# A change to a kernel

A Trainium2 kernel in raw Bass. Each change is traced through the code before it is run; then its result is given, and at the end why.

## The inputs

From the reference program:

~~~python
D_MODEL = 1024
BATCH = 1
SEQ = 256
DEPTH = 2
N_HEADS = 8
N_KV_HEADS = 2
HEAD_DIM = 64
ATTN_WIDTH = N_HEADS * HEAD_DIM
KV_WIDTH = N_KV_HEADS * HEAD_DIM
WINDOW = 128
BLOCK = 128
ROPE_DIM = HEAD_DIM // 4
ROPE_THETA = 500000.0
CONV_WIDTH = D_MODEL - ATTN_WIDTH
CONV_K = 3
MIX_WIDTH = ATTN_WIDTH + CONV_WIDTH
IN_WIDTH = ATTN_WIDTH + 2 * KV_WIDTH + 3 * CONV_WIDTH
SPLITS = (ATTN_WIDTH, ATTN_WIDTH + KV_WIDTH, ATTN_WIDTH + 2 * KV_WIDTH,
          ATTN_WIDTH + 2 * KV_WIDTH + CONV_WIDTH, ATTN_WIDTH + 2 * KV_WIDTH + 2 * CONV_WIDTH)
N_EXPERT_GROUPS = 4
EXPERTS_PER_GROUP = 8
N_EXPERTS = N_EXPERT_GROUPS * EXPERTS_PER_GROUP
TOP_K = 2
D_EXPERT = 512
MOE_BLOCK = 256
EPS = 1e-6
NEG_INF = -1e30
N_MIXERS = 2
D_FF = 2816
POOL_WINDOWS = (2, 4, 8, 16)
N_POOL_GROUPS = 4
POOL_GROUP = D_MODEL // N_POOL_GROUPS
N_HEADS_2 = 16
HEAD_DIM_2 = D_MODEL // N_HEADS_2
N_KV_GROUPS = 4
HEADS_PER_GROUP = N_HEADS_2 // N_KV_GROUPS
ROPE_DIM_2 = HEAD_DIM_2 // 4
def setup_inputs(seed=0):
    out = dict(first_inputs(seed))
    for name, value in second_inputs(seed + 1).items():
        if name != "x":
            out[name + "_2"] = value
    return out
def setup_inputs(seed=0):
    import zlib
    import numpy as np
    out = dict(_drawn_inputs(seed))
    spreads = {}
    factors = {'attn_sink': 8.0,
     'norm_conv_out': 2.841,
     'b_router_group': 18.464,
     'b_router_expert': 14.942,
     'nsa_cmp_pos_k_2': 7.785,
     'norm_attn_out': 3.454,
     'norm_ffn': 3.694}
    for name, (base, spread) in spreads.items():
        noise = np.random.default_rng([zlib.crc32(name.encode()), seed]).standard_normal(out[name].shape)
        drawn = base * np.exp(spread * noise) if base else spread * noise
        out[name] = __import__('jax').numpy.asarray(drawn.astype(out[name].dtype))
    for name, factor in factors.items():
        out[name] = (out[name] * factor).astype(out[name].dtype)
    return out
~~~

## The kernel

This version passes the check below. Parts that the changes do not touch are left out, as marked.

~~~python
from contextlib import ExitStack
import numpy as np
import concourse.bass as bass
from concourse import mybir
F32 = mybir.dt.float32
F32R = mybir.dt.float32r
I32 = mybir.dt.int32
ALU = mybir.AluOpType
ACT = mybir.ActivationFunctionType
AX_X = mybir.AxisListType.X
P = 128
SEQ, D = 256, 1024
TT = SEQ // P
KT = D // P
EPS = 1e-6
DH = 64
# ... lines 17 to 20 left out
CAP = 64
# ... lines 22 to 24 left out
FF = 2816
NCMP = 15
ROPE = 16
THETA = 500000.0
RING = 6
# ... lines 30 to 35 stand in the diff
CONSTS = {}
_at = 0
# ... lines 38 to 42 left out
def constants():
    c = np.zeros((P, N_CONSTS), np.float32)
    def put(name, a):
        lo, hi = CONSTS[name]
# ... lines 47 to 79 left out
class Follow:
    def __init__(self, step=None):
        self.step, self.n, self.p, self.per = step, {}, None, {}
    def past(self, sem, k=1):
        self.n[sem.name] = (sem, self.n.get(sem.name, (sem, 0))[1] + k)
    def to(self, sem, k=1):
        self.past(sem, k)
        v = self.n[sem.name][1]
        if self.p is not None:
# ... lines 89 to 95 stand in the diff
    def leave(self, passes):
        got = {k: v[1] - self.was.get(k, (0, 0))[1] for k, v in self.n.items()}
# ... lines 98 to 103 left out
def build(nc, a, out, stages):
    ctx = ExitStack()
    with ctx:
        def sb(name, shape, dt=F32):
            return ctx.enter_context(nc.sbuf_tensor(name, shape, dt))
        def sem(name):
            return ctx.enter_context(nc.semaphore(name))
        PS = ctx.enter_context(nc.psum_tensor("PS", [P, 8, 512], F32))
        ring = sb("ring", [P, RING, 4096])
        x = sb("x", [P, TT, D])
        hp = sb("hp", [P, TT, D])
        hT = sb("hT", [P, KT, SEQ])
        hT_at = nc.sbuf_base - 4 * KT * SEQ
# ... lines 117 to 119 left out
        work_at = nc.sbuf_base - 4 * WORK
        split = nc.alloc_sbuf_tensor_at("split", [P, SPLIT, 2, HALF], F32R, offset=work_at)
# ... lines 122 to 127 stand in the diff
        gaT = sb("gaT", [P, 2, 4])
        gcT = sb("gcT", [P, 2, 4])
        wr = sb("wr", [P, 2, KT, NG + NE])
        rbias = sb("rbias", [P, 2, NG + NE])
        sink = sb("sink", [P, 2, 8])
# ... lines 133 to 141 left out
        def const(name, parts=P):
            lo, hi = CONSTS[name]
# ... lines 144 to 147 left out
        class Carve:
            def __init__(self, start=0):
                self.at = start
            def __call__(self, *shape):
                n = int(np.prod(shape))
                v = work[:, self.at:self.at + n]
                self.at += n
                assert self.at <= WORK, self.at
                if len(shape) == 2:
                    v = v.rearrange("p (a b) -> p a b", a=shape[0])
                if len(shape) == 3:
                    v = v.rearrange("p (a b c) -> p a b c", a=shape[0], b=shape[1])
                return v
        S = Fields()
# ... lines 162 to 167 stand in the diff
        S.dve_step = sem("dve_step")
        S.act_step = sem("act_step")
        S.x_ready = sem("x_ready")
        S.root_ready = sem("root_ready")
        S.h_ready = sem("h_ready")
        S.hT_psum = sem("hT_psum")
        S.hT_even = sem("hT_even")
        S.hT_odd = sem("hT_odd")
        S.projected = sem("projected")
        S.act_took = sem("act_took")
        S.dve_took = sem("dve_took")
        S.turned_q = sem("turned_q")
        S.q_turned_act = sem("q_turned_act")
        S.q_turned_dve = sem("q_turned_dve")
        S.scored = sem("scored")
        S.masked = sem("masked")
        S.maxed = sem("maxed")
        S.exped = sem("exped")
        S.turned = sem("turned")
        S.turned_taken = sem("turned_taken")
        S.valued = sem("valued")
        S.o_taken = sem("o_taken")
        S.conv_gain = sem("conv_gain")
        S.conv_ss = sem("conv_ss")
        S.conv_root = sem("conv_root")
        S.ya_root = sem("ya_root")
        S.ya_psum = sem("ya_psum")
        S.yaT_ready = sem("yaT_ready")
        S.half_done = sem("half_done")
        S.acc_done = sem("acc_done")
        S.routed = sem("routed")
        S.gate_e = sem("gate_e")
        S.gate_exp = sem("gate_exp")
        S.marked = sem("marked")
# ... lines 202 to 211 stand in the diff
        S.hidden = sem("hidden")
        S.hc_ready = sem("hc_ready")
        S.compressed = sem("compressed")
        S.kc_ready = sem("kc_ready")
        S.cscored = sem("cscored")
        S.csub = sem("csub")
        S.cexp = sem("cexp")
        S.p_ready = sem("p_ready")
        S.p_turned = sem("p_turned")
        S.pT_ready = sem("pT_ready")
        S.cvalued = sem("cvalued")
        S.o_first = sem("o_first")
        S.gB_loaded = [sem(f"gB_loaded{i}") for i in range(2)]
        S.loaded = [sem(f"ring_loaded{i}") for i in range(RING)]
        def expert_sems(tag, loaded=None):
            s = Fields()
            s.high_made = sem(f"high_made_{tag}")
            s.low_made = sem(f"low_made_{tag}")
# ... lines 230 to 246 left out
        M = expert_sems("moe", S.loaded)
# ... lines 248 to 267 left out
        MB = mixer_views()
        def moe_views():
# ... lines 270 to 285 left out
            b.oh1, b.oh2, b.mk = c(TT, NE), c(TT, NE), c(TT, NE)
            b.s = c(12, TT)
# ... lines 288 to 296 stand in the diff
        pool_f = work[:, 2048:4096].rearrange("p (a b) -> p a b", a=TT)
        def nsa_views():
            c = Carve()
# ... lines 300 to 324 left out
        def z_view(s, g, r, h):
            src = PS[DH * (g % 2):DH * (g % 2 + 1), s, (g // 2) * SEQ:(g // 2 + 1) * SEQ]
            src = src.rearrange("p (n j r) -> p r j n", j=8, r=2)[:, r, :, h:h + NCMP]
# ... lines 328 to 332 left out
        def nsa_units():
            return [Unit(t=t, g=g, half=g % 2, gp=g // 2, tile=4 * (g // 2), br=br, nk=t + 1,
# ... lines 335 to 340 stand in the diff
        @block.sync
        def _(sp):
# ... lines 343 to 363 stand in the diff
                return a["w_expert_" + which][l, e].rearrange("(p k) n -> p k n", k=KT)
            PAIR = (("gate", 0), ("up", 0), ("gate", 1), ("down", 0), ("up", 1), ("down", 1))
            def pair_loads(l, s, e0, wait, ff):
                for j, (which, e) in enumerate(PAIR):
                    r = (n[0] + j) % RING
                    if wait:
                        sp.wait_ge(s.low_made, ff.to(s.low_made, 2))
                    k = 4 if which == "down" else KT
                    dst = ring[:, r, :].rearrange("p (k n) -> p k n", k=k)
                    sp.dma_start(dst, expert_src(l, e0 + e, which)).then_inc(s.loaded[r], 16)
            def moe_loads(l):
# ... lines 375 to 377 left out
                per = {M.low_made: UNITS}
                with sp.Fori(1, PAIRS) as p:
                    w.enter(p, per, first=1)
# ... lines 381 to 387 stand in the diff
                sp.wait_ge(S.flag_ready, w.to(S.flag_ready))
                most = sp.value_load(flag[0:1, 0:1], min_val=0, max_val=SEQ)
                with sp.If(most > CAP):
                    sp.wait_ge(M.low_made, w.after(M.low_made, UNITS))
# ... lines 392 to 397 left out
                    sp.wait_ge(s.low_made, v.to(s.low_made, UNITS))
            def mixer_loads(l):
                wi = a["w_in"][l]
                for lo, hi, k in ((0, 512, 2), (512, 768, 1), (1280, 1792, 2), (1792, 2304, 2), (768, 1280, 2)):
# ... lines 402 to 417 stand in the diff
                    wide(wi, lo, lo + 512, S.projected, 2)
                wide(wi, 2560, 2608, S.projected, 1)
# ... lines 420 to 443 left out
        def gain_list():
            g2 = a["norm_gains_2"]
            src = {"moe0": [a["norm_ffn"][0]], "moe1": [a["norm_ffn"][1]], "final": [a["norm_final"]],
                   "ffn00": [g2[0, 1]], "pool": [a["pool_scale_2"][0], g2[0, 3]], "ffn01": [g2[0, 5]],
# ... lines 448 to 476 stand in the diff
                par(w2v[:, :, :], a["nsa_cmp_wv2_2"][0].rearrange("(c p) d -> p c d", p=P))
                for s, name in enumerate(("nsa_cmp_pos_k_2", "nsa_cmp_pos_v_2")):
# ... lines 479 to 481 left out
            for i, (st, src) in enumerate(gains):
                if i >= 2:
                    pool.wait_ge(S.x_ready, gains[i - 2][0] + 1)
                pool.dma_start(gB[:, i % 2, :], src.partition_broadcast(P)).then_inc(S.gB_loaded[i % 2], 16)
                if i + 1 < len(gains) and st < stages.index("pool") <= gains[i + 1][0] if "pool" in stages else False:
# ... lines 487 to 493 stand in the diff
            n = [0]
            def slot():
                r = n[0] % RING
                n[0] += 1
                pe.wait_ge(S.loaded[r], w.to(S.loaded[r], 16))
                return r
            def view(r, k, width):
                return ring[:, r, 0:k * width].rearrange("p (k n) -> p k n", k=k)
            def transpose_h():
# ... lines 503 to 510 left out
                pe.wait_ge(S.hT_even, w.to(S.hT_even, 2))
                pe.wait_ge(S.hT_odd, w.to(S.hT_odd, 2))
            def tokens_out(r, width, banks, offs=(0, 0), each=True):
                wv = view(r, KT, width)
# ... lines 515 to 522 left out
            def channels_out(r, banks):
                wv = view(r, KT, 512)
# ... lines 525 to 533 left out
            def attend(units, b):
                def scores(i):
# ... lines 536 to 538 left out
                    lo = DH * u.half
# ... lines 540 to 623 left out
            def experts(s, f, passes, y):
# ... lines 625 to 631 left out
                def wide_sums(e, m, u):
                    for h in range(2):
                        pe.wait_ge(s.low_made, f.to(s.low_made))
                        for k in range(4):
                            for part in range(2):
                                wv = split[:, (u + h) % SPLIT, part, :].rearrange("p (k n) -> p k n", k=4)
                                last = pe.matmul(PS[:, 4 + m, :], xs[:, e, 4 * h + k, :], wv[:, k, :],
                                                 start=(h == 0 and k == 0 and part == 0),
                                                 stop=(h == 1 and k == 3 and part == 1))
                        last.then_inc(s.half_used, 1)
# ... lines 642 to 648 left out
                def down(u):
                    for h in range(2):
                        pe.wait_ge(s.low_made, f.to(s.low_made))
                        for k in range(2):
                            for part in range(2):
                                wv = split[:, (u + h) % SPLIT, part, :].rearrange("p (k n) -> p k n", k=2)
                                for c in range(2):
                                    last = pe.matmul(PS[:, 6 + c, :], hid[:, 2 * h + k, :],
                                                     wv[:, k, c * 512:(c + 1) * 512],
                                                     start=(h == 0 and k == 0 and part == 0),
                                                     stop=(h == 1 and k == 1 and part == 1))
                        last.then_inc(s.half_used, 1)
# ... lines 661 to 672 left out
                per = {s.onehot: 1, s.x_made: 2, s.low_made: UNITS, s.onehot_g: 1, s.g_taken: 1, s.gu_taken: 4,
# ... lines 674 to 703 left out
            def moe(l):
# ... lines 705 to 724 left out
                with pe.If(most > CAP):
                    experts(OV[l], Follow(), MORE * PAIRS, gB[:, l, :])
# ... lines 727 to 778 stand in the diff
                    for t in range(TT):
# ... lines 780 to 785 left out
                pe.wait_ge(S.hT_even, w.to(S.hT_even, 2))
                pe.wait_ge(S.hT_odd, w.to(S.hT_odd, 2))
                wv = view(slot(), 8, 256)
# ... lines 789 to 796 left out
                last.then_inc(S.acc_done, 1)
            def nsa():
# ... lines 799 to 825 left out
                for s in range(2):
                    wv = view(slot(), 16, 256)
# ... lines 828 to 845 left out
                for t in range(TT):
                    for h in range(16):
                        g, r = h // 4, h % 4
                        lo = DH * (g % 2)
# ... lines 850 to 867 left out
                for m in range(2):
                    wv = view(slot(), 4, D)
                    for t in range(TT):
                        for h in range(2):
                            for k in range(4):
                                last = pe.matmul(PS[:, 2 * t + h + 4, :], hT[:, 4 * m + k, t * P:(t + 1) * P],
                                                 wv[:, k, h * 512:(h + 1) * 512],
# ... lines 875 to 883 stand in the diff
                    moe(int(name[3]))
                elif name[:3] == "ffn":
                    ffn()
# ... lines 887 to 891 left out
        def _(act):
            w = Follow(S.act_step)
            seen_x = [False]
            counted = [0]
            def copy(o, i):
                return act.activation(o, i, ACT.Copy)
# ... lines 898 to 902 left out
            def roots(o, i, width, s):
                act.activation(o, i, ACT.Sqrt, bias=epsb[:, 0:1], scale=1.0 / width).then_inc(s, 1)
            def x_now():
                if seen_x[0]:
                    act.wait_ge(S.x_ready, w.to(S.x_ready))
# ... lines 908 to 927 stand in the diff
            def post(bank):
                squares(lambda t: PS[:, bank + 2 * t:bank + 2 * t + 2, :], lambda t: hp[:, t, :].rearrange(
                    "p (a b) -> p a b", a=2), ss)
                roots(root, ss, D, S.root_ready)
            def attend(units, b, sinks):
                def take(i):
                    act.wait_ge(S.turned, w.to(S.turned))
                    nk = units[i].nk
                    copy(b.PT[i % 2][:, 0:nk, :, :].rearrange("p k r q -> p k (r q)"), PS[:, 4:4 + nk, :]) \
                        .then_inc(S.turned_taken, 1)
                for i, u in enumerate(units):
# ... lines 939 to 946 left out
                    if i:
                        take(i - 1)
# ... lines 949 to 954 stand in the diff
                    copy(MB.q[:, t, :].rearrange("p (r h d) -> p h r d", h=2, r=4),
                         PS[:, 4 + t, :].rearrange("p (h r d) -> p h r d", h=2, r=4)).then_inc(S.act_took, 1)
                act.wait_ge(S.projected, w.to(S.projected))
                copy(MB.kv.rearrange("p a b -> p (a b)"), PS[:, 6, :]).then_inc(S.act_took, 1)
# ... lines 959 to 968 left out
                copy(MB.kT[:, 0, :], PS[:, 7, 0:SEQ]).then_inc(S.q_turned_act, 1)
# ... lines 970 to 989 left out
            def experts(s, f, first, passes, y):
                def high(u):
                    r = (first + u // 2) % RING
                    if u % 2 == 0:
                        act.wait_ge(s.loaded[r], f.to(s.loaded[r], 16))
                    copy(split[:, u % SPLIT, 0, :], ring[:, r, (u % 2) * HALF:(u % 2 + 1) * HALF]) \
                        .then_inc(s.high_made, 1)
# ... lines 997 to 1000 left out
                def silu():
                    act.wait_ge(s.gu_turned, f.to(s.gu_turned))
                    act.activation(EB.sE.rearrange("p a b -> p (a b)"), PS[:, 6, 0:4 * CAP], ACT.Silu) \
                        .then_inc(s.silu_done, 1)
# ... lines 1005 to 1052 left out
                per = {s.half_used: UNITS, s.gathered: 2, s.gu_turned: 2}
# ... lines 1054 to 1059 left out
            def moe(l):
# ... lines 1061 to 1069 left out
                with act.If(most > CAP):
                    experts(OV[l], Follow(), first_slot(f"moe{l}"), MORE * PAIRS, gB[:, l, :])
            def count_loads(name):
# ... lines 1073 to 1090 stand in the diff
                norm()
                take_hT(7)
                w.past(S.acc_done)
# ... lines 1094 to 1096 left out
            def nsa():
# ... lines 1098 to 1105 left out
                for t in range(TT):
                    act.wait_ge(S.projected, w.to(S.projected))
                    copy(NB.kvc[:, t, :], PS[:, t, :]).then_inc(S.act_took, 1)
# ... lines 1109 to 1127 left out
                for br in range(2):
                    act.wait_ge(S.turned_q, w.to(S.turned_q))
                    copy(NB.kT[br].rearrange("p a b -> p (a b)"), PS[:, 2 + br, :]).then_inc(S.q_turned_act, 1)
                for s in range(2):
                    act.wait_ge(S.hidden, w.to(S.hidden))
                    act.activation(NB.hc[:, s, :], PS[:, 4 + s, 0:120], ACT.Silu).then_inc(S.hc_ready, 1)
# ... lines 1134 to 1136 left out
                for t in range(TT):
                    act.wait_ge(S.p_turned, w.to(S.p_turned))
                    copy(NB.PcT[:, t, :, :].rearrange("p a b -> p (a b)"), PS[:, 2 + t, :]).then_inc(S.pT_ready, 1)
                for t in range(TT):
                    act.wait_ge(S.cvalued, w.to(S.cvalued))
                    copy(hp[:, t, :].rearrange("p (a b) -> p a b", a=2), PS[:, 4 + 2 * t:6 + 2 * t, :]) \
                        .then_inc(S.o_first, 1)
                attend(nsa_units(), NB, False)
# ... lines 1145 to 1152 stand in the diff
                    count_loads(name)
                    moe(int(name[3]))
                    counted[0] += RING * PAIRS
# ... lines 1156 to 1162 stand in the diff
                    nsa()
        @block.vector
        def _(v):
# ... lines 1166 to 1177 left out
            def norm(permute=True, gain=None):
                v.wait_ge(S.root_ready, w.to(S.root_ready))
                reciprocal(rstd, root)
                for t in range(TT):
# ... lines 1182 to 1185 left out
                    if gain is None:
                        i = v.tensor_scalar(o, xi, rstd[:, t:t + 1], None, ALU.mult)
                    else:
# ... lines 1189 to 1204 stand in the diff
                reciprocal(rstd, root)
                for t in range(TT):
                    v.scalar_tensor_tensor(hp[:, t, :], src(t), rstd[:, t:t + 1], gain, ALU.mult, ALU.mult).then_inc(S.dve_step, 1)
                    v.wait_ge(S.dve_step, w.to(S.dve_step))
                    v.scalar_tensor_tensor(x[:, t, :], hp[:, t, :], factor, x[:, t, :], ALU.mult, ALU.add).then_inc(S.x_ready if t else S.dve_step, 1)
# ... lines 1210 to 1212 left out
            def rotate(src, dst, t, tmp):
                n = src.shape[1]
                A = tmp[:, 0:n * ROPE].rearrange("p (h c) -> p h c", c=ROPE)
                B = tmp[:, 128:128 + n * ROPE].rearrange("p (h c) -> p h c", c=ROPE)
# ... lines 1217 to 1222 left out
                v.tensor_tensor(B[:, :, H2:ROPE], src[:, :, 0:H2], table("rope_s", H2, ROPE), ALU.mult).then_inc(S.dve_step, 1)
                v.wait_ge(S.dve_step, w.to(S.dve_step))
                return v.tensor_tensor(dst[:, :, 0:ROPE], A, B, ALU.add)
            def attend(units, b, sinks, finish):
                def stats(i):
# ... lines 1228 to 1241 left out
                    else:
# ... lines 1243 to 1245 left out
                        v.tensor_scalar(st[:, 0:4], st[:, 0:4], -1.0, None, ALU.mult).then_inc(S.dve_step, 1)
# ... lines 1247 to 1262 left out
                output(len(units) - 2)
                output(len(units) - 1)
# ... lines 1265 to 1270 stand in the diff
                for t in range(TT):
                    v.wait_ge(S.act_took, w.to(S.act_took))
# ... lines 1273 to 1327 left out
                def low(u):
                    r = (first + u // 2) % RING
                    v.wait_ge(s.high_made, f.to(s.high_made))
                    v.tensor_tensor(split[:, u % SPLIT, 1, :], ring[:, r, (u % 2) * HALF:(u % 2 + 1) * HALF],
                                    split[:, u % SPLIT, 0, :], ALU.subtract).then_inc(s.low_made, 1)
# ... lines 1333 to 1400 left out
            def moe(l):
                norm(gain=gain_rows())
                take_hT(None)
                B = EB
# ... lines 1405 to 1462 left out
                experts(M, w, first_slot(f"moe{l}"), PAIRS, B.pos, B.gate).then_inc(S.moe_added, 1)
# ... lines 1464 to 1466 left out
                with v.If(most > CAP):
# ... lines 1468 to 1472 left out
                    for r in range(MORE):
                        v.tensor_copy(B.gatev[:, :, r * NE:(r + 1) * NE], B.gate[:, :, 0:NE]).then_inc(f.step, 1)
                        v.wait_ge(f.step, f.to(f.step))
                        v.tensor_scalar(B.posv[:, :, r * NE:(r + 1) * NE], B.pos[:, :, 0:NE],
                                        float(CAP * (r + 1)), None, ALU.subtract).then_inc(f.step, 1)
                        v.wait_ge(f.step, f.to(f.step))
                    experts(OV[l], f, first_slot(f"moe{l}"), MORE * PAIRS, B.posv, B.gatev).then_inc(f.step, 1)
# ... lines 1480 to 1499 stand in the diff
                norm(permute=False)
                take_hT(7)
                scale = gain_rows()
                v.wait_ge(S.acc_done, w.to(S.acc_done))
                for t in range(TT):
                    v.tensor_tensor(pool_f[:, t, :], psum_rows(0)(t), scale, ALU.mult).then_inc(S.scaled, 1)
                    v.wait_ge(S.scaled, w.to(S.scaled))
                post(lambda t: pool_f[:, t, :], 1.0)
            def nsa():
# ... lines 1509 to 1585 left out
                def finish(i, u, o, fac):
                    lo = (1 + u.br) * 16 + 4 * u.g
                    v.tensor_tensor(fac, fac, NB.gts[:, u.t, lo:lo + 4], ALU.mult).then_inc(S.dve_step, 1)
                    v.wait_ge(S.dve_step, w.to(S.dve_step))
                    tmp = NB.tmp.rearrange("p (r d) -> p r d", r=4)
                    v.tensor_tensor(tmp, o, fac.unsqueeze(2).to_broadcast([P, 4, DH]), ALU.mult).then_inc(S.o_taken, 1)
                    v.wait_ge(S.o_taken, w.to(S.o_taken))
                    dst = hp[:, u.t, u.g * 256:(u.g + 1) * 256]
# ... lines 1594 to 1603 left out
            v.memset(epsb[:, :], EPS).then_inc(S.set_up, 1)
# ... lines 1605 to 1612 stand in the diff
                    moe(int(name[3]))
                elif name == "final":
                    gain = gain_rows()
                    v.wait_ge(S.root_ready, w.to(S.root_ready))
                    reciprocal(rstd, root)
                    for t in range(TT):
                        v.scalar_tensor_tensor(x[:, t, :], x[:, t, :], rstd[:, t:t + 1], gain,
# ... lines 1620 to 1626 stand in the diff
                    nsa()
NAMES = ["x", "norm_mix", "w_in", "attn_sink", "conv_w", "norm_attn_out", "norm_conv_out", "w_out", "norm_ffn",
# ... lines 1629 to 1648 left out
~~~

## The check

Each version is built for the chip and then run in the instruction-level simulator with its race detector on. The run must end, and the outputs must be finite and agree with the reference within bounds. A version can fail by a data race, a semaphore race, a deadlock, NaN or inf, wrong values, a read of memory that it has not written, or a refusal by the build. The simulator fills memory that was never written with NaN and refuses most reads of bytes that still belong to an earlier tile.

## Change 1, to the kernel above

~~~diff
--- before.py
+++ after.py
@@ -30,6 +30,8 @@
 HALF = 2048
 SPLIT = 3
 UNITS = 2 * RING
+BLOCK = 256
+BLOCKS = FF // BLOCK
 WORK = 15904
 STAGES = ["mix0", "moe0", "mix1", "moe1", "final", "ffn00", "pool", "ffn01", "ffn10", "nsa", "ffn11"]
 LOADS = {"mix": 7, "moe": RING * PAIRS, "fin": 0, "ffn": 18, "poo": 1, "nsa": 10}
@@ -89,7 +91,7 @@
             v = self.p * self.per[sem.name] + (v - self.per[sem.name] * self.first)
         return v
     def after(self, sem, k):
-        return self.n[sem.name][1] + k
+        return self.n.get(sem.name, (sem, 0))[1] + k
     def enter(self, p, per, first=0):
         self.p, self.per, self.first = p, {s.name: k for s, k in per.items()}, first
         self.was = {k: v for k, v in self.n.items()}
@@ -122,6 +124,10 @@
         S_COLS = SPLIT * 2 * HALF
         hid = nc.alloc_sbuf_tensor_at("hid", [P, 4, 2 * CAP], F32R, offset=work_at + 4 * S_COLS)
         H_COLS = 4 * 2 * CAP
+        hT_high = nc.alloc_sbuf_tensor_at("hT_high", [P, KT, SEQ], F32R, offset=hT_at)
+        hT_low = nc.alloc_sbuf_tensor_at("hT_low", [P, KT, SEQ], F32R, offset=work_at + 4 * S_COLS)
+        ffn_hid = nc.alloc_sbuf_tensor_at("ffn_hid", [P, 2, 2, SEQ], F32R,
+                                          offset=work_at + 4 * (S_COLS + KT * SEQ))
         xs = nc.alloc_sbuf_tensor_at("xs", [P, 2, KT, 2 * CAP], F32R, offset=hT_at)
         gT = sb("gT", [P, 9, KT])
         cw = sb("cw", [P, 2, 3, 4])
@@ -162,6 +168,7 @@
         S.set_up = sem("set_up")
         S.const_loaded = sem("const_loaded")
         S.x_loaded = sem("x_loaded")
+        S.mix_param_loaded = sem("mix_param_loaded")
         S.param_loaded = sem("param_loaded")
         S.means_loaded = sem("means_loaded")
         S.x_stored = sem("x_stored")
@@ -202,10 +209,13 @@
         S.ranked = sem("ranked")
         S.flag_ready = sem("flag_ready")
         S.moe_added = sem("moe_added")
-        S.ffn_gu = sem("ffn_gu")
+        S.ffn_high = sem("ffn_high")
+        S.ffn_low = sem("ffn_low")
+        S.ffn_used = sem("ffn_used")
         S.ffn_silu = sem("ffn_silu")
+        S.ffn_step = sem("ffn_step")
         S.ffn_h = sem("ffn_h")
-        S.ffn_down = sem("ffn_down")
+        S.hT_low = sem("hT_low")
         S.scaled = sem("scaled")
         S.z_built = sem("z_built")
         S.z_pos = sem("z_pos")
@@ -288,9 +298,9 @@
             return b
         EB = moe_views()
         def ffn_views():
-            c = Carve()
+            c = Carve(S_COLS + KT * SEQ + 2 * 2 * SEQ)
             b = Fields()
-            b.sF, b.hF = c(2, SEQ), c(4, SEQ)
+            b.sF = c(2, SEQ)
             return b
         FB = ffn_views()
         pool_means = work[:, 0:2048].rearrange("p (a b c) -> p a b c", a=TT, b=4)
@@ -335,6 +345,20 @@
                                     qT=NB.qrT, kT=NB.kT[br], v=NB.v[br],
                                     mask=const("causal")[:, P * (1 - t):SEQ])
                     for br in range(2) for t in range(TT) for g in range(4)]
+        def buffer_of(b, kind):
+            if kind == "down":
+                return 1 if b < BLOCKS - 1 else 2
+            if kind == "gate":
+                return 2 if b else 0
+            return 0 if b else 1
+        def half_of(first, b, kind):
+            r = (first + 3 * (b // 2) + ("gate", "up", "down").index(kind)) % RING
+            if kind == "down":
+                return ring[:, r, (b % 2) * HALF:(b % 2 + 1) * HALF].rearrange("p (k n) -> p k n", k=KT), r
+            width = min(512, FF - (b // 2) * 512)
+            src = ring[:, r, 0:KT * width].rearrange("p (k n) -> p k n", k=KT)
+            return src[:, :, (b % 2) * BLOCK:(b % 2 + 1) * BLOCK], r
+        FFN_GAIN = {"ffn00": 2, "ffn01": 3, "ffn10": 4, "ffn11": 6}
         def first_slot(stage):
             return sum(LOADS[name[:3]] for name in stages[:stages.index(stage)])
         block = ctx.enter_context(nc.Block())
@@ -343,21 +367,23 @@
             w = Follow()
             free = []
             n = [0]
-            def load(dst, src, used, k):
+            def load(dst, src, used, k, passed=None):
                 r = n[0] % RING
                 if n[0] >= RING:
-                    s, m = free[n[0] - RING]
+                    s, m, over = free[n[0] - RING]
+                    if over:
+                        w.past(over)
                     sp.wait_ge(s, w.to(s, m))
                 sp.dma_start(dst(r), src).then_inc(S.loaded[r], 16)
-                free.append((used, k))
+                free.append((used, k, passed))
                 n[0] += 1
             def cols(r_, k, width):
                 return lambda r: ring[:, r, 0:k * width].rearrange("p (k n) -> p k n", k=k)
             def wide(src, lo, hi, used, k):
                 load(cols(0, KT, hi - lo), src[:, lo:hi].rearrange("(p k) n -> p k n", k=KT), used, k)
-            def rows(src, lo, hi, used, k):
+            def rows(src, lo, hi, used, k, passed=None):
                 m = (hi - lo) // P
-                load(cols(0, m, D), src[lo:hi, :].rearrange("(k p) n -> p k n", p=P), used, k)
+                load(cols(0, m, D), src[lo:hi, :].rearrange("(k p) n -> p k n", p=P), used, k, passed)
             def expert_src(l, e, which):
                 if which == "down":
                     return a["w_expert_down"][l, e].rearrange("(f p) n -> p f n", p=P)
@@ -381,7 +407,7 @@
                     pair_loads(l, M, 2 * p, True, w)
                     w.leave(PAIRS - 1)
                 for which, e in PAIR:
-                    free.append((M.low_made, 2))
+                    free.append((M.low_made, 2, None))
                 n[0] += RING
             def more_loads(l):
                 s = OV[l]
@@ -402,16 +428,14 @@
                     wide(wi, lo, hi, S.projected, k)
                 rows(a["w_out"][l], 512, 1024, S.acc_done, 1)
                 rows(a["w_out"][l], 0, 512, S.acc_done, 1)
-            def chunk_loads(i, j, f, width, used, final, dyn=False):
+            def ffn_loads(i, j):
                 wg, wu, wd = a["ffn_w_gate_2"][i, j], a["ffn_w_up_2"][i, j], a["ffn_w_down_2"][i, j]
-                m = width // P
-                wide(wg, f, f + width, S.ffn_gu, m)
-                wide(wu, f, f + width, S.ffn_gu, 0)
-                rows(wd, f, f + width, S.acc_done if final else S.ffn_down, 1)
-            def ffn_loads(i, j):
-                for f in range(0, FF, 512):
-                    width = min(512, FF - f)
-                    chunk_loads(i, j, f, width, None, f + width == FF)
+                for lo in range(0, FF, 512):
+                    hi = min(lo + 512, FF)
+                    last = hi == FF
+                    wide(wg, lo, hi, S.ffn_low, 0 if last else 1 if lo else 3)
+                    wide(wu, lo, hi, S.ffn_low, 0 if last else 1)
+                    rows(wd, lo, hi, S.ffn_low, 1 if last else 4, S.acc_done if last else None)
             def nsa_loads():
                 wi = a["nsa_w_in_2"][0]
                 for lo in range(0, 2560, 512):
@@ -448,29 +472,32 @@
                    "ffn10": [g2[1, 1]], "nsa": [g2[1, 3]], "ffn11": [g2[1, 5]]}
             return [(i, s) for i, name in enumerate(stages) for s in src.get(name, [])]
         gains = gain_list()
-        N_PARAMS = [0]
+        N_PARAMS = [0, 0]
         @block.gpsimd
         def _(pool):
             w = Follow()
-            def par(dst, src):
-                pool.dma_start(dst, src).then_inc(S.param_loaded, 16)
-                N_PARAMS[0] += 16
+            def par(dst, src, first=False):
+                pool.dma_start(dst, src).then_inc(S.mix_param_loaded if first else S.param_loaded, 16)
+                N_PARAMS[0 if first else 1] += 16
             with nc.allow_non_contiguous_dma(reason="small parameters, transposed"):
                 g2 = a["norm_gains_2"]
-                for n, src in enumerate((a["norm_mix"][0], a["norm_mix"][1], g2[0, 0], g2[0, 4], g2[1, 0],
-                                         g2[1, 2], g2[1, 4])):
-                    par(gT[:, n, :], src.rearrange("(p k) -> p k", k=KT))
-                par(gT[:, 7, :], g2[0, 2].rearrange("(k p) -> p k", p=P))
+                def mixer_params(l):
+                    for t in range(3):
+                        par(cw[:, l, t, :], a["conv_w"][l, t].rearrange("(c p) -> p c", p=P), l == 0)
+                    par(sink[:, l, :], a["attn_sink"][l].partition_broadcast(P), l == 0)
+                    par(gcT[:, l, :], a["norm_conv_out"][l].rearrange("(c p) -> p c", p=P), l == 0)
+                    par(gaT[:, l, :], a["norm_attn_out"][l].rearrange("(c p) -> p c", p=P), l == 0)
+                par(gT[:, 0, :], a["norm_mix"][0].rearrange("(p k) -> p k", k=KT), True)
+                mixer_params(0)
                 for l in range(2):
-                    for t in range(3):
-                        par(cw[:, l, t, :], a["conv_w"][l, t].rearrange("(c p) -> p c", p=P))
-                    par(gaT[:, l, :], a["norm_attn_out"][l].rearrange("(c p) -> p c", p=P))
-                    par(gcT[:, l, :], a["norm_conv_out"][l].rearrange("(c p) -> p c", p=P))
                     par(wr[:, l, :, 0:NG], a["w_router_group"][l].rearrange("(p k) n -> p k n", k=KT))
                     par(wr[:, l, :, NG:], a["w_router_expert"][l].rearrange("(p k) n -> p k n", k=KT))
                     par(rbias[:, l, 0:NG], a["b_router_group"][l].partition_broadcast(P))
                     par(rbias[:, l, NG:], a["b_router_expert"][l].partition_broadcast(P))
-                    par(sink[:, l, :], a["attn_sink"][l].partition_broadcast(P))
+                mixer_params(1)
+                for n, src in enumerate((a["norm_mix"][1], g2[0, 0], g2[0, 4], g2[1, 0], g2[1, 2], g2[1, 4])):
+                    par(gT[:, n + 1, :], src.rearrange("(p k) -> p k", k=KT))
+                par(gT[:, 7, :], g2[0, 2].rearrange("(k p) -> p k", p=P))
                 par(pbias[:, :], a["pool_b_2"].rearrange("o g e -> o (g e)"))
                 for h in range(2):
                     par(w2k[:, :, h * DH:(h + 1) * DH], a["nsa_cmp_wk2_2"][0].rearrange("(c p) d -> p c d", p=P))
@@ -487,7 +514,7 @@
                     pool.wait_ge(S.x_ready, stages.index("pool"))
                     pool.dma_start(pool_means, a["means"].rearrange("(t p) w q -> p t w q", p=P)) \
                         .then_inc(S.means_loaded, 16)
-        PARAMS = N_PARAMS[0]
+        MIX_PARAMS, PARAMS = N_PARAMS
         @block.tensor
         def _(pe):
             w = Follow()
@@ -727,52 +754,48 @@
             def ffn():
                 transpose_h()
                 clear_acc()
-                def run(tiles, final):
-                    taken = {}
-                    def take(c, m):
-                        if (c, m) not in taken:
-                            taken[c, m] = slot_at(c, m)
-                        return taken[c, m]
-                    def gate_up(i):
-                        c, ft, width, _ = tiles[i]
-                        for m in range(2):
-                            wv = view(take(c, m), KT, width)
-                            for k in range(KT):
-                                last = pe.matmul(PS[:, 4 + i % 4, m * SEQ:(m + 1) * SEQ],
-                                                 wv[:, k, ft * P:(ft + 1) * P], hT[:, k, :],
-                                                 start=(k == 0), stop=(k == KT - 1))
-                        last.then_inc(S.ffn_gu, 1)
-                    def down(i):
-                        c, ft, width, end = tiles[i]
-                        wv = view(take(c, 2), width // P, D)
-                        pe.wait_ge(S.ffn_h, w.to(S.ffn_h))
+                def wide_sums(b, kind):
+                    bank = 4 + 2 * (b % 2) + (kind == "up")
+                    pe.wait_ge(S.ffn_low, w.to(S.ffn_low))
+                    for ft in range(2):
+                        n_ = 0
+                        for k in range(KT):
+                            for part, hx in ((0, hT_high), (0, hT_low), (1, hT_high)):
+                                wv = split[:, buffer_of(b, kind), part, :].rearrange("p (k n) -> p k n", k=KT)
+                                last = pe.matmul(PS[:, bank, ft * SEQ:(ft + 1) * SEQ], wv[:, k, ft * P:(ft + 1) * P],
+                                                 hx[:, k, :], start=(n_ == 0), stop=(n_ == 3 * KT - 1))
+                                n_ += 1
+                    last.then_inc(S.ffn_used, 1)
+                def down(b):
+                    pe.wait_ge(S.ffn_low, w.to(S.ffn_low))
+                    pe.wait_ge(S.ffn_h, w.to(S.ffn_h))
+                    for ft in range(2):
                         for t in range(TT):
-                            for h in range(2):
-                                last = pe.matmul(PS[:, 2 * t + h, :], FB.hF[:, i % 4, t * P:(t + 1) * P],
-                                                 wv[:, ft, h * 512:(h + 1) * 512], start=False, stop=False,
-                                                 skip_group_check=True)
-                        if end:
-                            last.then_inc(S.acc_done if final and i == len(tiles) - 1 else S.ffn_down, 1)
-                    base = n[0]
-                    def slot_at(c, m):
-                        r = (base + 3 * c + m) % RING
-                        pe.wait_ge(S.loaded[r], w.to(S.loaded[r], 16))
-                        return r
-                    gate_up(0)
-                    for i in range(len(tiles)):
-                        if i + 1 < len(tiles):
-                            gate_up(i + 1)
-                        down(i)
-                    n[0] += 3 * (tiles[-1][0] + 1)
-                whole = [(c, ft, 512, ft == 3) for c in range(2) for ft in range(4)]
-                per = {S.loaded[r]: 16 for r in range(RING)}
-                per[S.ffn_h] = 8
+                            for hpart, part in ((0, 0), (0, 1), (1, 0)):
+                                wv = split[:, buffer_of(b, "down"), part, :].rearrange("p (k n) -> p k n", k=2)
+                                for c in range(2):
+                                    last = pe.matmul(PS[:, 2 * t + c, :], ffn_hid[:, hpart, ft, t * P:(t + 1) * P],
+                                                     wv[:, ft, c * 512:(c + 1) * 512], start=False, stop=False,
+                                                     skip_group_check=True)
+                    last.then_inc(S.ffn_used if b < BLOCKS - 1 else S.acc_done, 1)
+                pe.wait_ge(S.hT_low, w.to(S.hT_low))
+                wide_sums(0, "gate")
+                wide_sums(0, "up")
                 with pe.Fori(0, 2) as p:
-                    w.enter(p, per)
-                    run(whole, False)
+                    w.enter(p, {S.ffn_low: 12, S.ffn_h: 4})
+                    for b in range(4):
+                        wide_sums(b + 1, "gate")
+                        wide_sums(b + 1, "up")
+                        down(b)
                     w.leave(2)
-                n[0] += RING
-                run([(0, ft, 512, ft == 3) for ft in range(4)] + [(1, ft, 256, ft == 1) for ft in range(2)], True)
+                for b in range(8, BLOCKS):
+                    if b + 1 < BLOCKS:
+                        wide_sums(b + 1, "gate")
+                        wide_sums(b + 1, "up")
+                    down(b)
+                for k in range(LOADS["ffn"]):
+                    w.past(S.loaded[n[0] % RING], 16)
+                    n[0] += 1
             def pool_mix():
                 pe.wait_ge(S.means_loaded, w.to(S.means_loaded, 16))
                 for c in range(KT):
@@ -875,9 +898,10 @@
                                                  start=(m == 0 and k == 0), stop=(m == 1 and k == 3))
                     last.then_inc(S.acc_done if m else S.half_done, 1)
             pe.wait_ge(S.const_loaded, w.to(S.const_loaded, 16))
-            pe.wait_ge(S.param_loaded, PARAMS)
             pe.wait_ge(S.set_up, w.to(S.set_up, 2))
             for name in stages:
+                if name == "moe0":
+                    pe.wait_ge(S.param_loaded, PARAMS)
                 if name[:3] == "mix":
                     mixer(int(name[3]))
                 elif name[:3] == "moe":
@@ -908,20 +932,19 @@
                 else:
                     act.wait_ge(S.x_loaded, w.to(S.x_loaded, 16))
                     act.wait_ge(S.set_up, w.to(S.set_up, 2))
-                    act.wait_ge(S.param_loaded, PARAMS)
                     seen_x[0] = True
             def norm():
                 x_now()
                 squares(lambda t: x[:, t, :], lambda t: hp[:, t, :], ss)
                 roots(root, ss, D, S.root_ready)
-            def take_hT(gain):
+            def take_hT(gain, dst=hT):
                 for b in (0, 2):
                     act.wait_ge(S.hT_psum, w.to(S.hT_psum))
                     if gain is None:
                         i = copy(hT[:, 2 * b:2 * b + 2, :].rearrange("p a b -> p (a b)"), PS[:, b, :])
                     else:
                         for k in range(2):
-                            i = act.activation(hT[:, 2 * b + k, :], PS[:, b, k * SEQ:(k + 1) * SEQ], ACT.Copy,
+                            i = act.activation(dst[:, 2 * b + k, :], PS[:, b, k * SEQ:(k + 1) * SEQ], ACT.Copy,
                                                scale=gT[:, gain, 2 * b + k:2 * b + k + 1])
                     i.then_inc(S.hT_even, 1)
                     w.past(S.hT_psum)
@@ -949,6 +972,8 @@
                 take(len(units) - 1)
             def mixer(l):
                 norm()
+                if l == 0:
+                    act.wait_ge(S.mix_param_loaded, MIX_PARAMS)
                 take_hT(l)
                 for t in range(TT):
                     act.wait_ge(S.projected, w.to(S.projected))
@@ -1073,18 +1098,46 @@
                 for k in range(counted[0], first_slot(name)):
                     w.past(S.loaded[k % RING], 16)
                 counted[0] = first_slot(name)
-            def ffn(gain):
+            def ffn(name):
                 norm()
-                take_hT(gain)
-                def run(n):
-                    for i in range(n):
-                        act.wait_ge(S.ffn_gu, w.to(S.ffn_gu))
-                        act.activation(FB.sF[:, i % 2, :], PS[:, 4 + i % 4, 0:SEQ], ACT.Silu).then_inc(S.ffn_silu, 1)
+                take_hT(FFN_GAIN[name], hT_high)
+                def high(b, kind):
+                    src, r = half_of(first_slot(name), b, kind)
+                    if b % 2 == 0:
+                        act.wait_ge(S.loaded[r], w.to(S.loaded[r], 16))
+                    copy(split[:, buffer_of(b, kind), 0, :].rearrange("p (k n) -> p k n", k=KT), src) \
+                        .then_inc(S.ffn_high, 1)
+                def silu(b):
+                    act.activation(FB.sF.rearrange("p a b -> p (a b)"), PS[:, 4 + 2 * (b % 2), :], ACT.Silu) \
+                        .then_inc(S.ffn_silu, 1)
+                def follow(b):
+                    if b + 1 < BLOCKS:
+                        act.wait_ge(S.ffn_used, w.to(S.ffn_used))
+                        high(b + 1, "up")
+                    act.wait_ge(S.ffn_used, w.to(S.ffn_used))
+                    high(b, "down")
+                    if b + 1 < BLOCKS:
+                        act.wait_ge(S.ffn_used, w.to(S.ffn_used))
+                        act.wait_ge(S.ffn_h, w.to(S.ffn_h))
+                        silu(b + 1)
+                    if b + 2 < BLOCKS:
+                        high(b + 2, "gate")
+                high(0, "gate")
+                high(0, "up")
+                high(1, "gate")
+                act.wait_ge(S.ffn_used, w.after(S.ffn_used, 1))
+                silu(0)
+                per = {S.ffn_used: 12, S.ffn_h: 4}
+                per.update({S.loaded[r]: 16 for r in range(RING)})
                 with act.Fori(0, 2) as p:
-                    w.enter(p, {S.ffn_gu: 8})
-                    run(8)
+                    w.enter(p, per)
+                    for b in range(4):
+                        follow(b)
                     w.leave(2)
-                run(6)
+                for b in range(8, BLOCKS):
+                    follow(b)
+                w.past(S.ffn_used, 1)
+                w.past(S.ffn_h)
                 act.wait_ge(S.acc_done, w.to(S.acc_done))
                 post(0)
             def pool_mix():
@@ -1145,8 +1198,9 @@
                 take_hT(None)
                 act.wait_ge(S.acc_done, w.to(S.acc_done))
                 post(4)
-            FFN_GAIN = {"ffn00": 2, "ffn01": 3, "ffn10": 4, "ffn11": 6}
             for name in stages:
+                if name == "moe0":
+                    act.wait_ge(S.param_loaded, PARAMS)
                 if name[:3] == "mix":
                     mixer(int(name[3]))
                 elif name[:3] == "moe":
@@ -1156,7 +1210,9 @@
                 elif name == "final":
                     norm()
                 elif name[:3] == "ffn":
-                    ffn(FFN_GAIN[name])
+                    count_loads(name)
+                    ffn(name)
+                    counted[0] += LOADS["ffn"]
                 elif name == "pool":
                     pool_mix()
                 elif name == "nsa":
@@ -1189,16 +1245,17 @@
                         i = v.scalar_tensor_tensor(o, xi, rstd[:, t:t + 1],
                                                    gain.rearrange("p (q k) -> p k q", k=KT), ALU.mult, ALU.mult)
                     i.then_inc(S.h_ready, 1)
-            def take_hT(gain):
+            def take_hT(gain, dst=hT):
                 for b in (1, 3):
                     v.wait_ge(S.hT_psum, w.to(S.hT_psum, 2))
                     if gain is None:
                         i = v.tensor_copy(hT[:, 2 * b:2 * b + 2, :].rearrange("p a b -> p (a b)"), PS[:, b, :])
                     else:
                         for k in range(2):
-                            i = v.tensor_scalar(hT[:, 2 * b + k, :], PS[:, b, k * SEQ:(k + 1) * SEQ],
+                            i = v.tensor_scalar(dst[:, 2 * b + k, :], PS[:, b, k * SEQ:(k + 1) * SEQ],
                                                 gT[:, gain, 2 * b + k:2 * b + k + 1], None, ALU.mult)
                     i.then_inc(S.hT_odd, 1)
+                w.past(S.hT_odd, 2)
             def post(src, factor):
                 gain = gain_rows()
                 v.wait_ge(S.root_ready, w.to(S.root_ready))
@@ -1265,6 +1322,8 @@
                 w.past(S.exped, 2)
             def mixer(l):
                 norm()
+                if l == 0:
+                    v.wait_ge(S.mix_param_loaded, MIX_PARAMS)
                 take_hT(l)
                 v.memset(MB.z[:, :, 0:1], 0.0)
                 v.memset(MB.z[:, :, SEQ + 1:SEQ + 2], 0.0)
@@ -1480,20 +1539,49 @@
                     v.wait_ge(f.step, f.to(f.step))
                 v.tensor_copy(flag_f[:, :], rstd[:, 0:1]).then_inc(S.x_ready, 1)
                 v.wait_ge(S.x_ready, w.to(S.x_ready))
-            FG = {"ffn00": 2, "ffn01": 3, "ffn10": 4, "ffn11": 6}
-            def ffn(gain):
+            def ffn(name):
                 norm()
-                take_hT(gain)
-                def run(n):
-                    for i in range(n):
-                        v.wait_ge(S.ffn_silu, w.to(S.ffn_silu))
-                        v.tensor_tensor(FB.hF[:, i % 4, :], PS[:, 4 + i % 4, SEQ:2 * SEQ], FB.sF[:, i % 2, :],
-                                        ALU.mult).then_inc(S.ffn_h, 1)
+                gain = FFN_GAIN[name]
+                take_hT(gain, hT_high)
+                v.wait_ge(S.hT_odd, w.after(S.hT_odd, 0))
+                v.wait_ge(S.hT_even, w.after(S.hT_odd, 0))
+                for k in range(KT):
+                    last = v.scalar_tensor_tensor(hT_low[:, k, :], PS[:, k // 2, (k % 2) * SEQ:(k % 2 + 1) * SEQ],
+                                                  gT[:, gain, k:k + 1], hT_high[:, k, :], ALU.mult, ALU.subtract)
+                last.then_inc(S.hT_low, 1)
+                def low(b, kind):
+                    src, _ = half_of(first_slot(name), b, kind)
+                    v.wait_ge(S.ffn_high, w.to(S.ffn_high))
+                    at = split[:, buffer_of(b, kind), :, :].rearrange("p a (k n) -> p a k n", k=KT)
+                    v.tensor_tensor(at[:, 1], src, at[:, 0], ALU.subtract).then_inc(S.ffn_low, 1)
+                def follow(b):
+                    if b + 1 < BLOCKS:
+                        low(b + 1, "up")
+                    v.wait_ge(S.ffn_used, w.to(S.ffn_used, 0))
+                    w.past(S.ffn_used, 3)
+                    v.wait_ge(S.ffn_silu, w.to(S.ffn_silu))
+                    sF = FB.sF
+                    v.tensor_tensor(sF, PS[:, 5 + 2 * (b % 2), :].rearrange("p (k s) -> p k s", k=2), sF, ALU.mult) \
+                        .then_inc(S.ffn_step, 1)
+                    v.wait_ge(S.ffn_step, w.to(S.ffn_step))
+                    v.tensor_copy(ffn_hid[:, 0], sF).then_inc(S.ffn_step, 1)
+                    v.wait_ge(S.ffn_step, w.to(S.ffn_step))
+                    v.tensor_tensor(ffn_hid[:, 1], sF, ffn_hid[:, 0], ALU.subtract).then_inc(S.ffn_h, 1)
+                    low(b, "down")
+                    if b + 2 < BLOCKS:
+                        low(b + 2, "gate")
+                low(0, "gate")
+                low(0, "up")
+                low(1, "gate")
+                w.past(S.ffn_used, 2)
                 with v.Fori(0, 2) as p:
-                    w.enter(p, {S.ffn_silu: 8})
-                    run(8)
+                    w.enter(p, {S.ffn_high: 12, S.ffn_used: 12, S.ffn_silu: 4, S.ffn_step: 8})
+                    for b in range(4):
+                        follow(b)
                     w.leave(2)
-                run(6)
+                for b in range(8, BLOCKS):
+                    follow(b)
+                w.past(S.ffn_used, -3)
                 w.past(S.acc_done)
                 post(psum_rows(0), 0.5)
             def pool_mix():
@@ -1605,8 +1693,9 @@
             v.memset(zeros, 0.0).then_inc(S.set_up, 1)
             v.wait_ge(S.x_loaded, w.to(S.x_loaded, 16))
             v.wait_ge(S.const_loaded, w.to(S.const_loaded, 16))
-            v.wait_ge(S.param_loaded, PARAMS)
             for name in stages:
+                if name == "moe0":
+                    v.wait_ge(S.param_loaded, PARAMS)
                 if name[:3] == "mix":
                     mixer(int(name[3]))
                 elif name[:3] == "moe":
@@ -1620,7 +1709,7 @@
                                                ALU.mult, ALU.mult).then_inc(S.x_ready if t else S.dve_step, 1)
                         v.wait_ge(S.x_ready if t else S.dve_step, w.to(S.x_ready if t else S.dve_step))
                 elif name[:3] == "ffn":
-                    ffn(FG[name])
+                    ffn(name)
                 elif name == "pool":
                     pool_mix()
                 elif name == "nsa":
~~~

### Trace

1. The hunks, in the diff's order.
 - `BLOCK`/`BLOCKS` = 256/11; `after` tolerates a semaphore not yet counted.
 - `hT_high` aliases `hT` as F32R; `hT_low` and `ffn_hid` lie in the work area; `sF` is moved behind them and `hF` goes.
 - Semaphores: `mix_param_loaded`, `ffn_high`, `ffn_low`, `ffn_used`, `ffn_step`, `hT_low` are new; `ffn_gu` and `ffn_down` go.
 - `buffer_of` and `half_of` are new; `FFN_GAIN` is moved here from scalar.
 - sync: the free list becomes triples; `ffn_loads` frees ring slots by `ffn_low`.
 - gpsimd: parameters are reordered onto two semaphores.
 - tensor: `ffn` is rewritten with three-product sums from `split`, gate/up in banks 4..7 and `down` in banks 0..3; the parameter wait moves to moe0.
 - scalar: `take_hT(dst)`, the mix parameter wait, and a new `ffn` with `high`, `silu`, `follow`.
 - vector: `take_hT` passes `hT_odd`; a new `ffn` with `hT_low`, `low`, `follow`.

2. Space in the work area, in columns of 4 bytes. `S_COLS` = 3·2·2048 = 12288; `hT_low` adds 2048, to 14336; `ffn_hid` adds 2·2·256 = 1024, to 15360; `sF` adds 512, to 15872. `WORK` is 15904, so it fits with 32 columns left. `hT_high` has the bytes of `hT`. No SBUF tensor grows.

3. Parameters. Does mix0 read something no longer waited for? The first group holds `gT[:, 0]` and, for l = 0, `cw`, `sink`, `gcT`, `gaT`. ACT and DVE both wait for `MIX_PARAMS` before `take_hT(0)`. Everything else waits for all of `PARAMS` at moe0. Both waits are for the full total, so no partial DMA increment can satisfy them. The printed tensor code shows no parameter read in mix0; parts of the mixer are left out.

4. Order of splits. DVE `low` order: g0, u0, g1, then u1, d0, g2, then u2, d1, g3, and so on to u10, d9, then d10. PE waits `ffn_low` for g0, u0, g1, u1, d0, g2, u2, d1, ..., g10, u10, d9, d10. They agree. Each loop pass carries 4·3 = 12, as in `per`. ACT `high` follows the same order, and `low` waits one `ffn_high` each.

5. Reuse of the three `split` buffers. PE counts: g0 1, u0 2, g1 3, u1 4, d0 5, g2 6, u2 7, d1 8.
 - ACT follow(0): it waits 1 and writes u1 in buffer 0 (g0's); waits 2 and writes d0 in buffer 1 (u0's); waits 3, runs silu(1), and writes g2 in buffer 2 (g1's). All are covered.
 - follow(1): 4 for buffer 0 (u1), 5 for buffer 1 (d0), 6 for silu(2) and buffer 2 (g2).
 - follow(10): it waits 31, which is u10; d10 goes in buffer 2, whose last reader g10 is 30. Covered.
 - The final PE total is 22 + 10 = 32; ACT waits up to 31 and passes 1. DVE goes 2 + 11·3 − 3 = 32. Both counts close.

6. DVE `follow(b)` waits `ffn_used` ≥ 2, 5, 8, ... For b = 1, 5 means d0 is done, so `ffn_hid` may be overwritten and u1 (4) is in bank 7. `sF`: silu(b+1) waits `ffn_h` of b. Bank 4: g2 needs low(g2), which comes after DVE's multiply of b = 0 in the DVE stream and after ACT's high(g2), itself after silu(1). Since `low` depends on `ffn_high`, and ACT's queue is strict FIFO by the Trainium skill's TensorE page, silu(0) has been consumed through `ffn_silu` anyway. Bank 5 is likewise behind the multiply. These close.

7. Ring slots. The first gate slot is freed after 3 lows (g1), the up slot at 4 (u1), the down slot at 8 (d1). Next chunk: g3 at 9, u3 at 10, d3 at 14. This matches 3, 1, 4, 1, 1, 4. The last chunk frees with 0, 0, 1: all three at d10. ACT's `loaded` waits: in the four blocks of one pass each of the six slots is waited once (u1 and g1 share slots already waited). `per` of 16 per slot fits. `half_of` for b = 10 uses width 256, as the load does. Closed.

8. The start of `ffn`, across engines. PE runs `transpose_h()`, whose end waits `hT_even` and `hT_odd` by 2 each, then `clear_acc()`, and only later `pe.wait_ge(S.hT_low, w.to(S.hT_low))`. DVE runs `take_hT(gain, hT_high)`, waits for `hT_odd` and `hT_even`, then eight instructions
 `v.scalar_tensor_tensor(hT_low[:, k, :], PS[:, k // 2, ...], ..., hT_high[:, k, :], ALU.mult, ALU.subtract)`.
 These read PSUM banks 0, 0, 1, 1, 2, 2, 3, 3: the transposed `h` itself, a second time. Before the change banks 0..3 were last read by the two `take_hT` halves, and `hT_even`/`hT_odd` announced that.

9. What does `clear_acc()` write? Its body is left out. `down` accumulates into `PS[:, 2 * t + c, :]`, which is banks 0..3, with `start=False` on every matmul, and `post(0)` and `psum_rows(0)` read the sums there. The transposes have just left `h` in those same banks (ACT and DVE take them as `PS[:, b, ...]`, b = 0..3). So the clearing must fall on banks 0..3 after the transposes, and PE is the engine that issues it in this position. Can it be ordered behind the eight reads? The only increment after them is `last.then_inc(S.hT_low, 1)`, a semaphore new in this diff, and PE's wait for it stands after `clear_acc()`. The function is unchanged, so it cannot hold that wait.

10. The race by hand, in ffn00. When both `hT_even` and `hT_odd` have risen by 2, PE and DVE are released by the same events. PE begins to overwrite bank 0 with zeros while DVE's k = 0 read of bank 0 begins; DVE has seven more reads to go, bank 3 last, and PE's clears can reach bank 3 before it. Nothing orders either direction. The Trainium skill's PSUM page says that a TensorE write and a VectorE read of one bank and quadrant at once raise a collision, with wrong data for the reader. Beyond the collision, `hT_low` could become 0 − `hT_high`.

11. Remaining places. DVE waits `hT_even` with its count of `hT_odd`; both rise by 2 per transposition in the printed code, so the value matches. The operands of `hT_low` are one PSUM tensor and one SBUF tensor, plus a pointer scalar, which is legal. The later PE reads of `hT_low` are behind its semaphore.

12. Weighing: block pipeline, slots, counts and space close. The fault is in step 10: `clear_acc()` on PE and the second reading of banks 0..3 on DVE are unordered on every schedule, at the first `ffn00`, after mix0 to final have run. The one uncertainty is that the body of `clear_acc` is unseen, but the accumulation with `start=False` fixes its banks. The forecast is a data race in PSUM.

Verdict before the run: it fails with a data race (chance of passing: 6 in 100).

### Result

The version failed with a data race.

~~~text
PsumBankConflict: PSUM bank conflict (core 0): DVE READ(PS) and the earlier PE WRITE(PS) both use PSUM bank 0, partitions 0-31, and nothing orders them: the earlier instruction is PE instruction #5175 and engine DVE is only synchronized with PE instructions through #5174.
Prior Instruction I-2262 :  PE Matmult wait:S[hT_odd]>=10 out=[dt.float32@PS_set:[[4096, 128], [1, 512]]] in=[dt.float32@rows1_set+32768:[[1024, 1], [1, 512]], dt.float32@rows1_set+32768:[[1024, 1], [1, 128]]] start_tensor_calc=True stop_tensor_calc=False tile_size=(32, 128) tile_position=(32, 0) 
Current Instruction I-9582 : DVE TensorScalarPtr wait:S[hT_even]>=10 out=[dt.float32r@hT_low_52_set:[[2048, 128], [1, 256]]] in=[dt.float32@PS_set:[[4096, 128], [1, 256]], dt.float32@gT_set+16:[[72, 128], [1, 1]], dt.float32r@hT_high_51_set:[[2048, 128], [1, 256]]] op0=AluOpType.mult reverse0=False op1=AluOpType.subtract reverse1=False apply_transpose=False is_tensor_scalar_addr=False is_scalar_tensor_tensor=True is_tensor_tensor_scan=False negate_second_output=False 
~~~

## Trying a fix

Step 10 already found this. The earlier PE Matmult, #5175, waits for `hT_odd` >= 10 and writes bank 0; DVE's first `hT_low` read there waits for `hT_even` >= 10 and knows PE only through #5174. The `S.hT_low` wait must precede `clear_acc()`, leaving the matmuls covered too.

~~~diff
--- before.py
+++ after.py
@@ -754,4 +754,5 @@
             def ffn():
                 transpose_h()
+                pe.wait_ge(S.hT_low, w.to(S.hT_low))
                 clear_acc()
                 def wide_sums(b, kind):
@@ -779,5 +780,4 @@
                                                      skip_group_check=True)
                     last.then_inc(S.ffn_used if b < BLOCKS - 1 else S.acc_done, 1)
-                pe.wait_ge(S.hT_low, w.to(S.hT_low))
                 wide_sums(0, "gate")
                 wide_sums(0, "up")
~~~

`hT_low` rises after DVE's eighth read, so PE clears banks 0 to 3 only when all eight are done. DVE needs nothing from PE after the transposes, so no cycle arises, and the semaphore is still counted once per `ffn`. Space is unchanged. The recounted `split`, `ffn_used`, `ffn_low` and ring totals close. The main risk is a second fault later in the new pipeline, which the run never reached. Chance of passing: 84 in 100.

The patched version passed the check.

The run confirms the moved wait and, for the simulator, the later pipeline; the patched version was not run on a chip. The patch cures the fault and keeps the whole change. It gives up the clears' overlap with the eight reads, which was the fault itself. The forecast's "DVE needs nothing from PE after the transposes" is true only up to the rise of `hT_low`: `follow` later waits for `ffn_used`.

## Why change 1 failed

The rule comes from the message and the Trainium skill's PSUM page: a TensorE write and a VectorE read of one bank and quadrant need ordering. That page says a collision raises an error and gives readers wrong data, so a chip is exposed too; without overlap, late reads would still see cleared data. Before the change the `take_hT` halves were the last readers of these banks, so their two semaphores sufficed.

The trace in hindsight. The forecast was right, for the right cause; steps 8 to 10 decided it. One clause of step 7 is false: with 0, 0, 1 the last chunk's gate and up slots are freed at 32 lows, which is d9, and only its down slot at 33, d10; since g10 is low 30 and u10 is low 31, the slots still close. Step 9's "only increment" is too strong: DVE's later increments of `ffn_low`, `ffn_step` and `ffn_h` also follow the eight reads, but in `ffn` PE waits for `ffn_low` and `ffn_h` only after `clear_acc()` and never for `ffn_step`, so the conclusion stands. Step 9 rested on the left-out body of `clear_acc`, inferring its banks from `start=False` in `down`; the message settles this for bank 0, with a PE matmul write. Step 11's equal counts of `hT_even` and `hT_odd` are consistent with 10 on both waits. The recounts hold: 32 `ffn_used`, 33 lows per call, 15872 of 15904 columns. The pass of the patched version, which keeps the block pipeline and the parameter split, is consistent with the closing counts of steps 2 to 7, that clause apart.

To carry over. When a change adds a later reader of a PSUM bank that another engine clears or reuses, check that the clear or reuse is ordered after the new reader too, for example by a wait for a semaphore raised after it, and not only after the older readers.
